# A change to a kernel

A Trainium2 kernel in raw Bass for eight cores. Each change is traced through the code before it is run; then its result is given, and at the end why.

## The inputs

From the reference program:

~~~python
D_MODEL = 1024
BATCH = 8
SEQ = 2048
DEPTH = 1
D_MIX = D_MODEL
N_DN_HEADS = 4
DN_HEAD_DIM = 128
D_DN = N_DN_HEADS * DN_HEAD_DIM
D_SC = D_MIX - D_DN
DN_CONV = 4
SC_CONV = 3
CHUNK = 64
D_FF = 4 * D_MODEL
EPS = 1e-6
D_IN = 4 * D_DN + 2 * N_DN_HEADS + 3 * D_SC
SPLIT_OFFSETS = (3 * D_DN, 4 * D_DN, 4 * D_DN + N_DN_HEADS, 4 * D_DN + 2 * N_DN_HEADS,
                 4 * D_DN + 2 * N_DN_HEADS + D_SC, 4 * D_DN + 2 * N_DN_HEADS + 2 * D_SC)
def setup_inputs(seed: int = 0) -> dict:
    key = jax.random.key(seed)
    ks = jax.random.split(key, 20)
    L, D = DEPTH, D_MODEL
    def nrm(k, shape, scale):
        return jax.random.normal(k, shape, jnp.float32) * scale
    def gain(k, shape):
        return 1.0 + 0.02 * jax.random.normal(k, shape, jnp.float32)
    dt = jnp.exp(jax.random.uniform(ks[9], (L, N_DN_HEADS), jnp.float32,
                                    float(np.log(1e-3)), float(np.log(1e-1))))
    return {
        "x": jax.random.normal(ks[0], (BATCH, SEQ, D), jnp.float32),
        "c": jax.random.normal(ks[1], (BATCH, D), jnp.float32),
        "w_ada": nrm(ks[2], (L, D, 6 * D), 0.5 * D ** -0.5),
        "b_ada": nrm(ks[3], (L, 6 * D), 0.01),
        "pre_mix_norm_w": gain(ks[4], (L, D)),
        "post_mix_norm_w": gain(ks[5], (L, D)),
        "w_in": nrm(ks[6], (L, D, D_IN), D ** -0.5),
        "dn_conv_w": nrm(ks[7], (L, DN_CONV, 3 * D_DN), DN_CONV ** -0.5),
        "dn_a_log": jnp.log(jax.random.uniform(ks[8], (L, N_DN_HEADS), jnp.float32, 1.0, 16.0)),
        "dn_dt_bias": dt + jnp.log(-jnp.expm1(-dt)),
        "dn_norm_w": gain(ks[10], (L, DN_HEAD_DIM)),
        "sc_conv_w": nrm(ks[11], (L, SC_CONV, D_SC), SC_CONV ** -0.5),
        "w_out": nrm(ks[12], (L, D_MIX, D), D_MIX ** -0.5),
        "pre_ffn_norm_w": gain(ks[13], (L, D)),
        "post_ffn_norm_w": gain(ks[14], (L, D)),
        "w_ff1": nrm(ks[15], (L, D, D_FF), D ** -0.5),
        "w_ff2": nrm(ks[16], (L, D_FF, D), D_FF ** -0.5),
    }
~~~

## The kernel

This version passes the check below. Parts that the changes do not touch are left out, as marked.

~~~python
import contextlib
import numpy as np
import ml_dtypes
import concourse.bass as bass
import concourse.mybir as mybir
from concourse.bass_utils import run_bass_kernel_spmd
F32 = mybir.dt.float32
BF16 = mybir.dt.bfloat16
ALU = mybir.AluOpType
AF = mybir.ActivationFunctionType
NCORES = 8
SEQ = 2048
D = 1024
DIN = 3592
NH = 4
DH = 128
DFF = 4096
EPS = 1e-6
NT = SEQ // 128
GT = 4
NGR = NT // GT
GTOK = GT * 128
NEG = -1e9
WIN_C0 = [0, 512, 1024, 1536, 2056, 2568, 3080]
WIN_Q, WIN_Z, WIN_B, WIN_C, WIN_H = 0, 3, 4, 5, 6
GATE_C0 = 2048
TB = 2
NG = NT // TB
NHS = 8
NBLK = NG * 4
NPRE = 4
NACC = 3
DN_STEPS = 25
def v4(ap):
    return ap.rearrange("p (h n) -> p h n", h=4)
def bc_inner(col4):
    return col4.unsqueeze(2).to_broadcast([128, 4, 128])
def bc_mid(m):
    return m.unsqueeze(1).to_broadcast([128, 4, 128])
class Ticks:
    def __init__(self):
        self.parts = [{}, {}, {}]
        self.now = 0
        self.small = set()
    def room(self, lag):
        while any(self.now + lag + d in self.small for d in (-1, 0, 1)):
            lag += 1
        self.small.add(self.now + lag)
        return lag
    def put(self, part, lag, step):
        self.parts[part].setdefault(self.now + lag, []).append(step)
    def listed(self):
        end = max(max(p) for p in self.parts if p) + 1
        return [s for n in range(end) for p in self.parts for s in p.get(n, [])]
def spread(items, a, b):
    return [(a + (b - a) * (i + 0.5) / len(items), it) for i, it in enumerate(items)]
def order_a():
    tk = Ticks()
    def half(kind, idx, part, second):
        tk.put(0, 0, (kind, idx, part, second))
        if not second:
            return
        if kind == "q":
            g, c = idx // 12, idx % 12
            tk.put(1, 0, ("q", idx, 0, 2))
            for j in range(3):
                tk.put(1, 1 + j, ("q", idx, 0, 3 + j))
            tk.put(1, 4, ("q", idx, 0, 6))
            tk.put(1, 5, ("q", idx, 0, 7))
            if c < 8 and c % 2 == 1:
                tk.put(1, 6, ("ssq", g * 4 + c // 2, 0, 0))
                tk.put(1, tk.room(7), ("ssq", g * 4 + c // 2, 0, 1))
            if c == 7:
                for k in range(3):
                    tk.put(1, 10 + k, ("gb", g, 0, k))
                lag = tk.room(13)
                for k in range(3):
                    tk.put(1, lag + k, ("gb", g, 0, 3 + k))
        elif kind == "z":
            tk.put(1, 0, ("z", idx, 0, 2))
            tk.put(1, 0, ("z", idx, 0, 3))
        elif kind == "sc":
            tk.put(1, 0, ("sc", idx, part, 2))
            if part == 1:
                for j in range(3):
                    tk.put(1, 1 + j, ("sc", idx, 1, 3 + j))
        elif kind == "op":
            tk.put(1, 0, ("op", idx, part, 2))
    def ln_group(g, at, gap):
        for p in range(2):
            t0 = g * GT + 2 * p
            base = at + p * 4 * gap
            for a in range(2):
                for k in range(3):
                    tk.put(1, base + a * gap + k, ("ln", t0 + a, 0, k))
            tk.put(1, base + 2 * gap + 2, ("ht", t0 // 2, 0, 0))
            tk.put(0, base + 2 * gap + 3, ("ht", t0 // 2, 0, 1))
    delta = sorted([(t * DN_STEPS / 2.0 + k, t, k) for t in range(NT) for k in range(DN_STEPS)])
    ln_group(0, 0, 3)
    tk.now += 22
    at, ready, cur = 0, [], None
    for r in range(NGR + 1):
        more = r < NGR
        units = []
        if more:
            tk.put(0, 0, ("gates", r, 0, 0))
            tk.small.add(tk.now)
            units += spread([("q", r * 12 + c, 0) for c in range(12)], 0, 0.85)
        if r > 0:
            ss = []
            for i in range(4 * r - 4, 4 * r):
                ss += [("sc", i, 0), ("sc", i, 1), ("z", i, 0), ("sc", i, 2)]
            units += spread(ss, 0, 0.9)
        units = [it for _, it in sorted(units)]
        if r + 1 < NGR:
            ln_group(r + 1, 2, 6 if r > 0 else 3)
        ada = [("ada", j, 0, 0) for j in range(4, 12)] if r == 1 else []
# ... lines 118 to 123 left out
        while units or cur or at < n_dn or ada or side or (ready and not more):
# ... lines 125 to 127 left out
                cur = None
            else:
                late = any(u[0] == "sc" for u in units)
                due = [x for x in ready if x[0] <= tk.now and not (x[1][1] // GT == r - 1 and (late or n < 54))]
                if due and (not units or (n // 2) % 4 == 3):
                    cur = due[0][1]
                    ready.remove(due[0])
                elif units:
                    cur = units.pop(0)
                if cur:
                    half(*cur, 0)
            if ada and n % 4 == 2:
                tk.put(1, tk.room(0), ada.pop(0))
            if side and n >= 6 and not (units and side[0][0][1] > 0):
                for step in side.pop(0):
# ... lines 143 to 173 left out
OA = order_a()
OB = order_b()
RING = {}
# ... lines 177 to 179 left out
RING_USER = {n: key for key, n in RING.items()}
RING_DONE = {}
# ... lines 182 to 185 left out
PRE_USE = {}
# ... lines 187 to 189 left out
PRE_USER = {n: key for key, n in PRE_USE.items()}
ACC_USE = {}
# ... lines 192 to 194 left out
ACC_USER = {n: key for key, n in ACC_USE.items()}
T0_USE = [(_s[0], _s[1]) for _s in OA if (_s[0] == "ht" and _s[3] == 0) or (_s[0] == "dn" and _s[3] == 24) or (_s[0] == "lnb" and _s[3] == 7 and _s[1] % 2 == 0)]
T1_USE = [(_s[0], _s[1]) for _s in OA if (_s[0] == "ht" and _s[3] == 0) or (_s[0] == "dn" and _s[3] == 2) or (_s[0] == "lnb" and _s[3] == 7 and _s[1] % 2 == 0)]
SM_AT = {}
# ... lines 199 to 201 left out
PE_MARKS = ["gr", "tr", "mk", "kk", "qk", "x0"]
# ... lines 203 to 205 left out
ACT_MARKS = ["egr", "DT", "X0"]
# ... lines 207 to 209 left out
DVE_MARKS = ["vk", "qke", "BT", "att", "W0"] + ["Y%d" % _k for _k in range(1, 7)] + ["r", "S", "ov", "on", "onz"]
POOL_MARKS = ["grep", "dg", "pw"]
PE_AT = {m: i + 1 for i, m in enumerate(PE_MARKS)}
ACT_AT = {m: i + 1 for i, m in enumerate(ACT_MARKS)}
DVE_AT = {m: i + 1 for i, m in enumerate(DVE_MARKS)}
POOL_AT = {m: i + 1 for i, m in enumerate(POOL_MARKS)}
PD_FILLS = ["gr", "kk", "qk", "x0"]
# ... lines 217 to 219 left out
PD_FREED = {"gr": ("act", "DT"), "kk": ("dve", "BT"), "qk": ("dve", "att"), "x0": ("act", "X0"),
            "s1": ("dve", "r"), "pr": ("act", "vn"), "o": ("dve", "on"), "s3": ("dve", "S")}
for _k in range(1, 7):
    PD_FREED.update({"y%d" % _k: ("dve", "Y%d" % _k), "x%d" % _k: ("act", "X%d" % _k), "w%d" % _k: ("act", "W%d" % _k)})
PD_NO = {m: i for i, m in enumerate(PD_FILLS)}
FF_AT = [next(s for s in OA if s[0] == "dn" and s[1:] == (15, 0, 0)), [s for s in OA if s[0] == "sc" and s[2:] == (2, 2)][-1]]
def build_program():
    nc = bass.Bass("TRN2", target_bir_lowering=False)
    def din(name, shape, dt=F32):
        return nc.dram_tensor(name, list(shape), dt, kind="ExternalInput").ap()
    x_d = din("x", [SEQ, D])
    ccol_d = din("ccol", [128, 8])
    wada_d = din("w_ada", [D, 6 * D]).rearrange("(kc p) n -> p kc n", p=128)
# ... lines 233 to 238 left out
    win_d = din("w_in", [D, DIN]).rearrange("(kc p) n -> p kc n", p=128)
# ... lines 240 to 250 left out
    out_d = nc.dram_tensor("out", [SEQ, D], F32, kind="ExternalOutput").ap()
    st = contextlib.ExitStack()
    with st:
        TOTAL = 212736
        arena_t = st.enter_context(nc.sbuf_tensor("arena", [128, TOTAL // 2], BF16))
        class Arena:
            def __init__(self, base, size):
                self.base, self.size, self.cur = base, size, 0
            def alloc(self, nbytes, dt=BF16):
                nbytes = (nbytes + 15) // 16 * 16
                assert self.cur + nbytes <= self.size, (self.cur, nbytes, self.size)
                off = self.base + self.cur
                self.cur += nbytes
                ap = arena_t[:, off // 2:(off + nbytes) // 2]
                return ap.bitcast(F32) if dt == F32 else ap
        P_SZ, R1_SZ, R3_SZ, A_SZ = 16 * 1024, 64 * 1024, 34 * 1024, 64 * 1024
        BS_SZ = TOTAL - (P_SZ + R1_SZ + R3_SZ + A_SZ)
        R1_BASE, R3_BASE, A_BASE, BS_BASE = P_SZ, P_SZ + R1_SZ, P_SZ + R1_SZ + R3_SZ, P_SZ + R1_SZ + R3_SZ + A_SZ
        AP_ = Arena(0, P_SZ)
        R1 = arena_t[:, R1_BASE // 2:R3_BASE // 2]
        R3 = arena_t[:, R3_BASE // 2:A_BASE // 2]
        RA = arena_t[:, A_BASE // 2:BS_BASE // 2]
        WIN_BYTES = 8 * DIN * 2
        A1t = Arena(R1_BASE + WIN_BYTES, R1_SZ - WIN_BYTES)
        AA = Arena(A_BASE, A_SZ)
        ABw = Arena(BS_BASE, 16 * 1024)
        ABt = Arena(BS_BASE + 16 * 1024, 12 * 1024)
        ABs = Arena(BS_BASE + 28 * 1024, BS_SZ - 28 * 1024)
        pbanks = [st.enter_context(nc.psum_tensor("pb%d" % i, [128, 512], F32)) for i in range(6)]
        pbanks = [t[:, :] for t in pbanks]
        ptbs = [st.enter_context(nc.psum_tensor("ptb%d" % i, [128, 1024], BF16)) for i in range(2)]
        ptbs = [t[:, :] for t in ptbs]
        PD = [pbanks[2:4], pbanks[4:6]]
# ... lines 284 to 307 left out
        ysq = AP_.alloc(128, F32)
        win_s = [R1[:, i * 4096:(i + 1) * 4096].rearrange("p (k n) -> p k n", k=8) for i in range(7)]
        wgate_s = R1[:, 7 * 4096:7 * 4096 + 64].rearrange("p (k n) -> p k n", k=8)
        wout_s = ABw.alloc(16 * 1024).rearrange("p (k n) -> p k n", k=8)
        bst = Arena(BS_BASE, 2048).alloc(2048, F32)
        wst = [R3[:, i * 4096:(i + 1) * 4096].rearrange("p (k n) -> p k n", k=8) for i in range(4)]
        o17 = R3.rearrange("p (k n) -> p k n", k=8)
        ocatT = o17[:, :, 128:128 + SEQ]
        yT = o17[:, :, 0:SEQ]
        qkvT = [AA.alloc(12 * GTOK * 2).rearrange("p (c n) -> p c n", c=12)]
        hT3 = AA.alloc(8 * GTOK * 2).rearrange("p (k n) -> p k n", k=8)
        hTs = [ocatT[:, :, (g + 1) * GTOK:(g + 2) * GTOK] for g in range(NGR - 1)] + [hT3]
        wst2 = hT3
        PREB = (GTOK + 3) * 4
        PRE = [AA.alloc(PREB, F32) for _ in range(2)]
        ACC = [AA.alloc(GTOK * 4, F32) for _ in range(2)]
        qkvT.append(AA.alloc(12 * GTOK * 2).rearrange("p (c n) -> p c n", c=12))
        Sst = AA.alloc(2048, F32)
        XN = [ABt.alloc(2048) for _ in range(2)]
        xin = ABt.alloc(4096, F32)
# ... lines 328 to 331 left out
        SQ = SQ_r.rearrange("p (c n) -> p c n", c=2)
        gx, ax, ss = A1t.alloc(128, F32), A1t.alloc(128, F32), A1t.alloc(128, F32)
        Lk, GG = A1t.alloc(64, F32), A1t.alloc(128, F32)
        class Group:
            def __init__(self):
                self.gl, self.vks = ABs.alloc(128, F32), ABs.alloc(128, F32)
                self.bd, self.egl, self.qeps = ABs.alloc(64, F32), ABs.alloc(64, F32), ABs.alloc(64, F32)
        GRP = [Group(), Group()]
        halo = ABs.alloc(12 * 3 * 4, F32).rearrange("p (c j) -> p c j", c=12)
        halo2 = ABs.alloc(4 * 2 * 4, F32).rearrange("p (c j) -> p c j", c=4)
        SCOL = [ABs.alloc(16, F32) for _ in range(4)]
# ... lines 343 to 354 left out
                self.kdec, self.vtok = self.vk[:, 0:512], self.vk[:, 512:1024]
                self.Y = ay.alloc(1024)
                self.oc = ABs.alloc(48, F32)
        DNS = [Set(AA, AA), Set(AA, A1t)]
        ff1_s = [R1[:, i * 4096:(i + 1) * 4096].rearrange("p (k n) -> p k n", k=8) for i in range(8)]
        ff2_s = RA.rearrange("p (k n) -> p k n", k=32)
        AB2 = Arena(BS_BASE, 28 * 1024)
        XB = [None, None, AB2.alloc(4096, F32), AB2.alloc(4096, F32)]
        hidT = [AB2.alloc(NHS * TB * 128 * 2).rearrange("p (k n) -> p k n", k=NHS) for _ in range(2)]
        XB[0], XB[1] = AB2.alloc(4096, F32), AB2.alloc(4096, F32)
        RT = [AB2.alloc(2048, F32) for _ in range(2)]
        BCL = [ABs.alloc(16, F32) for _ in range(2)]
        BCE = [ABs.alloc(16, F32) for _ in range(2)]
        XN2 = [SQ_r, ACC[2].bitcast(BF16), early.bitcast(BF16)]
        ETM = [crep_r.bitcast(F32), masks_r.bitcast(F32)]
        def xn2_of(t):
            return XN2[min(t, 2)]
        def sem(name):
            return st.enter_context(nc.semaphore(name))
        const_in = [sem("const_in%d" % i) for i in range(12)]
        ones_set = sem("ones_set")
        cact_act = sem("cact_act")
        cact_dve = sem("cact_dve")
        coef_pool = sem("coef_pool")
        wst_in = [sem("wst_in%d" % i) for i in range(4)]
        wst2_in = sem("wst2_in")
        bst_in = [sem("bst_in%d" % i) for i in range(2)]
        ada_dve = sem("ada_dve")
        win_in = [sem("win_in%d" % i) for i in range(7)]
        gate_in = sem("gate_in")
        wout_in = [sem("wout_in%d" % i) for i in range(2)]
        wout_rdy = sem("wout_rdy")
        ring_pe = sem("ring_pe")
        sm_act = sem("sm_act")
        xin_in = sem("xin_in")
        ln_act = sem("ln_act")
        ln_pool = sem("ln_pool")
        ht_pe = sem("ht_pe")
# ... lines 393 to 433 left out
        ADA_POS = {0: 1, 1: 0, 3: 3, 4: 2}
        ADA_INC = {0: 1, 1: 2, 2: 2, 3: 1, 4: 2, 5: 2}
        ada_after = np.cumsum([ADA_INC[j // 2] for j in range(12)]).tolist()
        BST_USE = {j: i for i, j in enumerate([4, 5, 10, 11])}
        GBP, GBA = 11, 6
        def ring_done(kind, idx, part):
            return RING_DONE[(kind, idx, part)]
        def ring_bank(kind, idx, part):
            return pbanks[RING[(kind, idx, part)] % 2]
        def pre_of(kind, idx):
            return PRE[PRE_USE[(kind, idx)] % NPRE]
        def acc_of(kind, idx):
            return ACC[ACC_USE[(kind, idx)] % NACC]
        def mark(sems, table, size, t, m):
            return sems[t % 2], t // 2 * size + table[m]
        def pe_mark(t, m):
            return mark(d_pe, PE_AT, len(PE_MARKS), t, m)
        def act_mark(t, m):
            return mark(d_act, ACT_AT, len(ACT_MARKS), t, m)
        def dve_mark(t, m):
            return mark(d_dve, DVE_AT, len(DVE_MARKS), t, m)
        def pool_mark(t, m):
            return mark(d_pool, POOL_AT, len(POOL_MARKS), t, m)
        def set_bank(t, m):
            return PD[t % 2][(t // 2 * len(PD_FILLS) + PD_NO[m]) % 2]
        def heads():
            return [slice(h * 128, (h + 1) * 128) for h in range(NH)]
        def pre_free(eng, kind, idx):
            n = PRE_USE[(kind, idx)]
            if n < NPRE:
                return
            was, j = PRE_USER[n - NPRE]
            if was == "q":
                eng.wait_ge(qk_dve, j + 1)
                eng.wait_ge(halo_saved, j + 1)
            elif was == "z":
                eng.wait_ge(zg_dve, j + 1)
            else:
                eng.wait_ge(sc_conv1, j + 1)
                eng.wait_ge(halo2_saved, j + 1)
        def acc_free(eng, kind, idx):
            n = ACC_USE[(kind, idx)]
            if n < NACC:
                return
            was, j = ACC_USER[n - NACC]
            if was == "q":
                eng.wait_ge(qk_dve, j + 1)
            else:
                eng.wait_ge(sc_dve, j + 1)
        def old_group(eng, g, m):
            if g >= 2:
                for t in (4 * (g - 2) + 2, 4 * (g - 2) + 3):
                    eng.wait_ge(*dve_mark(t, m))
        def pe_program(pe):
            def fill(kind, idx, part):
# ... lines 489 to 497 left out
                elif was == "sc":
                    pe.wait_ge((sc_act, sc_ch, sc_dve)[at], j + 1)
                elif was == "op":
                    pe.wait_ge(yo_dve, 2 * j + at + 1)
                elif was == "ada":
                    pe.wait_ge(ada_dve, ada_after[j])
                else:
                    pe.wait_ge(sm_act, SM_AT[(was, j)])
                return pbanks[n % 2]
            def ada(j, ps):
                stg = wst[j] if j < 4 else wst2
                if j < 4:
                    pe.wait_ge(wst_in[j], 16)
                else:
                    pe.wait_ge(wst2_in, 16 * (j - 3))
                if j // 2 in (2, 5):
                    for kc in range(8):
                        i = pe.matmul(ps, lhsT=crep[:, kc, :], rhs=stg[:, kc, :], start=(kc == 0), stop=(kc == 7))
                else:
                    for fb in range(4):
                        for kc in range(8):
                            i = pe.matmul(ps[:, fb:fb + 1], lhsT=stg[:, kc, fb * 128:(fb + 1) * 128], rhs=cactb[:, kc:kc + 1],
                                          start=(kc == 0), stop=(kc == 7))
                i.then_inc(ring_pe, 1)
            def t_free(uses, n, act_side):
                if n == 0:
                    return
                was, j = uses[n - 1]
                if was == "ht":
                    pe.wait_ge(hT_act if act_side else hT_dve, 4 * (j + 1))
                elif was == "dn":
                    pe.wait_ge(*(act_mark(j, "oc") if act_side else dve_mark(j, "vk")))
                else:
                    pe.wait_ge(h2_act if act_side else h2_dve, 4)
            def lnb(t):
                pe.wait_ge(lb_act, 2 * t + 2)
                if t >= 2:
                    pe.wait_ge(h2_act, 4 * (t // 2))
                    pe.wait_ge(h2_dve, 4 * (t // 2))
                elif t == 0:
                    t_free(T0_USE, T0_USE.index(("lnb", 0)), True)
                    t_free(T1_USE, T1_USE.index(("lnb", 0)), False)
                for kc in range(8):
                    at = (kc % 4) * 256 + t % 2 * 128
                    i = pe.transpose(ptbs[kc // 4][:, at:at + 128], xn2_of(t)[:, kc * 128:(kc + 1) * 128], ident)
                i.then_inc(lb_pe, 1)
            pe.wait_ge(cact_dve, 13)
            pe.wait_ge(const_in[0], 16)
            for j in range(4):
                if j >= 2:
                    pe.wait_ge(ada_dve, ada_after[j - 2])
                ada(j, pbanks[j % 2])
            for kind, idx, part, step in OA:
                if kind == "ht" and step == 0:
                    pe.wait_ge(ln_act, 4 * idx + 4)
                    t_free(T0_USE, T0_USE.index(("ht", idx)), True)
                    t_free(T1_USE, T1_USE.index(("ht", idx)), False)
                    for a in range(2):
# ... lines 556 to 621 left out
                    def bank(m):
                        n = t // 2 * len(PD_FILLS) + PD_NO[m]
                        if n >= 2:
                            r0, was = divmod(n - 2, len(PD_FILLS))
                            eng, at = PD_FREED[PD_FILLS[was]]
                            pe.wait_ge(*(act_mark if eng == "act" else dve_mark)(2 * r0 + t % 2, at))
                        elif t < 2:
                            pe.wait_ge(ada_dve, ada_after[3])
                        return set_bank(t, m)
# ... lines 631 to 762 left out
        def act_program(act):
# ... lines 764 to 767 left out
            def lnb(t, k):
                xb, xn2 = XB[t % 4], xn2_of(t)
                bc = BCL[t % 2]
                if k == 4:
                    act.wait_ge(lb_dve, 5 * t + 5)
                    act.activation(out=xn2, in_=xb, func=AF.Square, accum_out=bc[:, 2:3]).then_inc(lb_act, 1)
                elif k == 6:
                    act.wait_ge(lb_pool, 4 * t + 4)
                    act.activation(out=xn2, in_=xb, func=AF.Identity, scale=bc[:, 3:4]).then_inc(lb_act, 1)
            def h2(g):
                act.wait_ge(lb_pe, TB * (g + 1))
                for kc in range(4):
                    act.activation(out=yT[:, kc, g * 256:(g + 1) * 256], in_=ptbs[0][:, kc * 256:(kc + 1) * 256], func=AF.Identity,
                                   bias=modc[:, 3, kc:kc + 1], scale=modc[:, 2, kc:kc + 1]).then_inc(h2_act, 1)
            for kind, idx, part, step in OA:
                if kind == "ln":
                    sc, xn = SCOL[idx % 4], XN[idx % 2]
                    if step == 0:
                        act.wait_ge(xin_in, 16 * (idx + 1))
                        if idx >= 2:
                            act.wait_ge(ht_pe, idx // 2)
                        act.activation(out=xn, in_=xin, func=AF.Square, accum_out=sc[:, 0:1]).then_inc(ln_act, 1)
                    elif step == 2:
                        act.wait_ge(ln_pool, 2 * idx + 2)
                        act.activation(out=xn, in_=xin, func=AF.Identity, scale=sc[:, 1:2]).then_inc(ln_act, 1)
                elif kind == "ht" and step == 1:
                    g = idx // 2
                    act.wait_ge(ht_pe, idx + 1)
# ... lines 796 to 827 left out
                elif kind == "gb":
                    G = GRP[idx % 2]
# ... lines 830 to 929 left out
        def dve_program(dve):
# ... lines 931 to 947 left out
            def ada(j, ps):
                vec, half = j // 2, j % 2
                had = ada_after[j] - ADA_INC[vec]
                dve.wait_ge(ring_pe, j + 1 if j < 4 else ring_done("ada", j, 0))
                if vec in (2, 5):
                    Gs = (Gm if vec == 2 else Gf)[:, half * 512:(half + 1) * 512]
                    u = BST_USE[j]
                    dve.wait_ge(bst_in[0], 16 * (u + 1))
                    dve.wait_ge(bst_in[1], 16 * (u + 1))
                    dve.tensor_tensor(out=Gs, in0=ps, in1=Gs, op=ALU.add).then_inc(ada_dve, 1)
                    dve.wait_ge(ada_dve, had + 1)
                    dve.tensor_tensor(out=Gs, in0=Gs, in1=bst, op=ALU.mult).then_inc(ada_dve, 1)
                else:
                    ci = ADA_POS[vec]
                    if j == 0:
                        for i in (9, 10, 11):
                            dve.wait_ge(const_in[i], 16)
                    dst = modc[:, ci, half * 4:(half + 1) * 4]
                    dve.tensor_tensor(out=dst, in0=ps[:, 0:4], in1=badac[:, vec, half * 4:(half + 1) * 4], op=ALU.add).then_inc(ada_dve, 1)
                    if vec in (1, 4):
                        wn = wnc[:, 0 if vec == 1 else 1, half * 4:(half + 1) * 4]
                        dve.wait_ge(ada_dve, had + 1)
                        dve.scalar_tensor_tensor(out=dst, in0=dst, scalar=1.0, in1=wn, op0=ALU.add, op1=ALU.mult).then_inc(ada_dve, 1)
# ... lines 971 to 994 left out
            def h2(g):
                dve.wait_ge(lb_pe, TB * (g + 1))
                for kc in range(4, 8):
                    dve.tensor_scalar(out=yT[:, kc, g * 256:(g + 1) * 256], in0=ptbs[1][:, (kc - 4) * 256:(kc - 3) * 256],
                                      scalar1=modc[:, 2, kc:kc + 1], scalar2=modc[:, 3, kc:kc + 1], op0=ALU.mult, op1=ALU.add).then_inc(h2_dve, 1)
            for j in range(4):
                ada(j, pbanks[j % 2])
            for kind, idx, part, step in OA:
# ... lines 1003 to 1044 left out
                elif kind == "sc" and step >= 2:
# ... lines 1046 to 1051 left out
                            dve.tensor_tensor(out=pre[:, 3:3 + GTOK], in0=ring_bank("sc", idx, 1), in1=pre[:, 3:3 + GTOK], op=ALU.mult).then_inc(sc_ch, 1)
# ... lines 1053 to 1061 left out
                    elif part == 2:
                        dve.wait_ge(ring_pe, ring_done(kind, idx, part))
                        dve.wait_ge(sc_conv1, idx + 1)
                        dve.tensor_tensor(out=ocatT[:, 4 + c, g * GTOK:(g + 1) * GTOK], in0=ring_bank("sc", idx, 2), in1=acc_of("sc", idx), op=ALU.mult).then_inc(sc_dve, 1)
                elif kind == "op":
                    if step == 0 and idx == 0 and part == 0:
                        for i in range(2):
                            dve.wait_ge(wout_in[i], 16)
                            dve.wait_ge(const_in[3], 16)
                            dve.tensor_scalar(out=wout_s[:, 0:4, i * 512:(i + 1) * 512], in0=wout_s[:, 0:4, i * 512:(i + 1) * 512], scalar1=nwc, scalar2=0.5, op0=ALU.mult, op1=ALU.mult).then_inc(wout_rdy, 1)
                    elif step == 2:
                        u = 2 * idx + part
                        dve.wait_ge(yo_act, u + 1)
                        dve.tensor_copy(out=yT[:, part * 4:(part + 1) * 4, idx * 128:(idx + 1) * 128], in_=v4(ring_bank("op", idx, part))).then_inc(yo_dve, 1)
# ... lines 1076 to 1102 left out
                        dve.tensor_tensor(out=B.att, in0=set_bank(t, "qk"), in1=B.DT, op=ALU.mult).then_inc(inc, 1)
# ... lines 1104 to 1165 left out
                            dve.wait_ge(ep_dve, 5 * t + 2 + nh)
                            dve.tensor_tensor(out=xb[:, hs], in0=xb[:, hs], in1=ETM[nh], op=ALU.add).then_inc(ep_dve, 1)
        def pool_program(pool):
            pool.memset(nhalf, -0.5).then_inc(coef_pool, 1)
            pool.memset(sgn8[:, 0:4], 1.0).then_inc(coef_pool, 1)
            pool.memset(sgn8[:, 4:8], -1.0).then_inc(coef_pool, 1)
            pool.memset(bias8[:, 4:8], 0.0).then_inc(coef_pool, 1)
            pool.memset(coef8[:, 4:8], -1.0).then_inc(coef_pool, 1)
            pool.memset(halo, 0.0).then_inc(halo_set, 1)
            pool.memset(halo2, 0.0).then_inc(halo_set, 1)
            pool.memset(Sst, 0.0).then_inc(s_set, 1)
            pool.memset(Sbf, 0.0).then_inc(s_set, 1)
            for j in range(4):
                pool.dma_start(out=wst[j], in_=wada_d[:, :, j * 512:(j + 1) * 512]).then_inc(wst_in[j], 16)
            pool.dma_start(out=wgate_s, in_=win_d[:, :, GATE_C0:GATE_C0 + 8]).then_inc(gate_in, 16)
            for i in (0, 1, 2, WIN_Z, WIN_C, WIN_H, WIN_B):
                pool.dma_start(out=win_s[i], in_=win_d[:, :, WIN_C0[i]:WIN_C0[i] + 512]).then_inc(win_in[i], 16)
            pool.dma_start(out=wst2, in_=wada_d[:, :, 4 * 512:5 * 512]).then_inc(wst2_in, 16)
            pool.wait_ge(const_in[4], 16)
            pool.tensor_copy(out=bias8[:, 0:4], in_=dtb).then_inc(coef_pool, 1)
            pool.wait_ge(cact_dve, 1)
            pool.tensor_copy(out=coef8[:, 0:4], in_=negA).then_inc(coef_pool, 1)
            pool.wait_ge(coef_pool, 7)
            pool.wait_ge(halo_set, 2)
            def root(out, in_, scale, shift, done, before):
                pool.tensor_scalar(out=out, in0=in_, scalar1=scale, scalar2=shift, op0=ALU.mult, op1=ALU.add).then_inc(done, 1)
                pool.wait_ge(done, before + 1)
                pool.tensor_tensor(out=out, in0=out, in1=nhalf[:, 0:1], op=ALU.pow).then_inc(done, 1)
            def lnb(t, k):
                bc = BCL[t % 2]
                if k == 1:
                    pool.wait_ge(lb_dve, 5 * t + 1)
                    root(bc[:, 1:2], bc[:, 0:1], 1.0 / D, EPS, lb_pool, 4 * t)
                elif k == 5:
                    pool.wait_ge(lb_act, 2 * t + 1)
                    root(bc[:, 3:4], bc[:, 2:3], 1.0 / D, EPS, lb_pool, 4 * t + 2)
            def load_ff1(i):
                pool.dma_start(out=ff1_s[i], in_=wff1_d[:, :, i * 512:(i + 1) * 512]).then_inc(ff1_in[i], 16)
            def load_ff2(i):
                pool.dma_start(out=ff2_s[:, i * 4:(i + 1) * 4, :], in_=wff2_d[:, i * 4:(i + 1) * 4, :]).then_inc(ff2_in[i], 16)
            for kind, idx, part, step in OA:
# ... lines 1207 to 1225 left out
                    pool.tensor_copy(out=pre_of("sc", idx)[:, 1:3], in_=halo2[:, c, :]).then_inc(pre2_head, 1)
# ... lines 1227 to 1229 left out
                    pool.tensor_copy(out=halo2[:, idx % 4, :], in_=pre_of("sc", idx)[:, GTOK + 1:GTOK + 3]).then_inc(halo2_saved, 1)
                elif kind == "gb":
                    G = GRP[idx % 2]
# ... lines 1233 to 1265 left out
                        pool.wait_ge(gb_pool, g0 + 10)
                        pool.tensor_tensor(out=Lk, in0=G.bd, in1=GG[:, 16:32], op=ALU.add).then_inc(gb_pool, 1)
                elif kind == "ada":
                    if idx < 11:
                        pool.wait_ge(ring_pe, ring_done("ada", idx, 0))
                        pool.dma_start(out=wst2, in_=wada_d[:, :, (idx + 1) * 512:(idx + 2) * 512]).then_inc(wst2_in, 16)
                    else:
                        pool.wait_ge(ada_dve, ada_after[11])
                        for i in range(2):
                            pool.dma_start(out=wout_s[:, :, i * 512:(i + 1) * 512], in_=wout_d[:, :, i * 512:(i + 1) * 512]).then_inc(wout_in[i], 16)
                elif kind == "lnb":
                    lnb(idx, step)
                elif kind == "dn":
                    t, g = idx, idx // GT
                    B, G, inc = DNS[t % 2], GRP[g % 2], d_pool[t % 2]
                    if step == 0:
                        pool.wait_ge(gb_pool, GBP * g + 7)
                        if t >= 2:
                            pool.wait_ge(*pe_mark(t - 2, "s3"))
                        pool.tensor_copy(out=v4(B.grep), in_=bc_inner(G.gl[:, t % GT * 8:t % GT * 8 + 4])).then_inc(inc, 1)
                    elif step == 4:
                        pool.wait_ge(*dve_mark(t, "BT"))
                        pool.affine_select(out=v4(B.BT), in_=v4(B.BT), pattern=[[0, 4], [1, 128]], compare_op=ALU.not_equal, fill=-1.0, base=0, channel_multiplier=-1).then_inc(inc, 1)
                    elif step == 22:
                        pool.wait_ge(*dve_mark(t, "ov"))
                        pool.tensor_tensor(out=B.oc[:, 8:12], in0=B.oc[:, 4:8], in1=nhalf, op=ALU.pow).then_inc(inc, 1)
                if (kind, idx, part, step) == FF_AT[0]:
                    pool.wait_ge(ring_pe, ring_done("q", 12 * NGR - 1, 0))
                    for i in range(3):
                        load_ff1(i)
                elif (kind, idx, part, step) == FF_AT[1]:
                    pool.wait_ge(sc_dve, 4 * NGR)
                    pool.wait_ge(zg_dve, NT)
                    pool.wait_ge(halo2_saved, 4 * NGR)
                    for t in range(NT - 8, NT - 4):
                        pool.wait_ge(*pe_mark(t, "qk"))
                        pool.wait_ge(*dve_mark(t, "qke"))
                    for i in (3, 4, 5, 6):
                        load_ff1(i)
                    for i in range(3):
                        load_ff2(i)
            for t in (NT - 2, NT - 1):
                pool.wait_ge(*dve_mark(t, "onz"))
                pool.wait_ge(*act_mark(t, "oc"))
            pool.wait_ge(lb_pe, TB)
            load_ff1(7)
            for i in range(3, 8):
                load_ff2(i)
            for kind, i0, i1, i2 in OB:
                if kind == "lnb":
# ... lines 1316 to 1321 left out
        def sp_program(sp):
            loads = [(ident, identb_d), (tri, tri_d), (masks, masks_d), (nwc, nw_d), (dtb, dtb_d.partition_broadcast(128)),
                     (alog, alog_d.partition_broadcast(128)), (ccol, ccol_d), (cwt, cw_d), (scwt, scw_d), (badac, badac_d), (wnc[:, 0, :], wprec_d), (wnc[:, 1, :], wpreffnc_d)]
            for i, (dst, src) in enumerate(loads):
                sp.dma_start(out=dst, in_=src).then_inc(const_in[i], 16)
            def load_b(j):
                vec, half = j // 2, j % 2
                cols = slice(half * 512, (half + 1) * 512)
                sp.dma_start(out=(Gm if vec == 2 else Gf)[:, cols], in_=bada_d[j * 512:(j + 1) * 512].partition_broadcast(128)).then_inc(bst_in[0], 16)
                sp.dma_start(out=bst, in_=(wpost_d if vec == 2 else wpostffn_d)[cols].partition_broadcast(128)).then_inc(bst_in[1], 16)
            for kind, idx, part, step in OA:
                if kind == "ln" and step == 0:
                    if idx >= 1:
                        sp.wait_ge(ln_act, 2 * idx)
                    sp.dma_start(out=xin, in_=x_d[idx * 128:(idx + 1) * 128, :]).then_inc(xin_in, 16)
                    if idx == 3:
                        load_b(4)
                elif kind == "ada" and idx in (4, 5, 10):
                    sp.wait_ge(ada_dve, ada_after[idx])
                    load_b({4: 5, 5: 10, 10: 11}[idx])
            sp.wait_ge(ln_act, 2 * NT)
            sp.wait_ge(ht_pe, NT // 2)
            for t in range(4):
                if t == 2:
                    sp.wait_ge(ring_pe, ring_done("op", NT - 1, 1))
                sp.dma_start(out=XB[t], in_=x_d[t * 128:(t + 1) * 128, :]).then_inc(xb_in[t], 16)
            for t in range(NT):
                sp.wait_ge(ep_dve, 5 * (t + 1))
                sp.dma_start(out=out_d[t * 128:(t + 1) * 128, :], in_=XB[t % 4]).then_inc(out_done[t % 4], 16)
                if t + 4 < NT:
                    sp.wait_ge(out_done[t % 4], 16 * (t // 4 + 1))
                    sp.dma_start(out=XB[t % 4], in_=x_d[(t + 4) * 128:(t + 5) * 128, :]).then_inc(xb_in[t % 4], 16)
            for i in range(4):
                sp.wait_ge(out_done[i], 16 * (NT // 4))
# ... lines 1356 to 1399 left out
def kernel(**inputs):
    nc = build_program()
    in_maps = make_in_maps(**inputs)
    res = run_bass_kernel_spmd(nc, in_maps, core_ids=list(range(NCORES)))
    return np.stack([np.asarray(r["out"], dtype=np.float32) for r in res.results], axis=0)
~~~

## The check

Each version is built for the chip and then run in the instruction-level simulator with its race detector on. The run must end, and the outputs must be finite and agree with the reference within bounds. A version can fail by a data race, a semaphore race, a deadlock, NaN or inf, wrong values, a read of memory that it has not written, or a refusal by the build. The simulator fills memory that was never written with NaN and refuses most reads of bytes that still belong to an earlier tile.

## Change 1, to the kernel above

~~~diff
--- before.py
+++ after.py
@@ -86,6 +86,7 @@
                     tk.put(1, 1 + j, ("sc", idx, 1, 3 + j))
         elif kind == "op":
             tk.put(1, 0, ("op", idx, part, 2))
+            tk.put(1, 1, ("op", idx, part, 3))
     def ln_group(g, at, gap):
         for p in range(2):
             t0 = g * GT + 2 * p
@@ -95,12 +96,19 @@
                     tk.put(1, base + a * gap + k, ("ln", t0 + a, 0, k))
             tk.put(1, base + 2 * gap + 2, ("ht", t0 // 2, 0, 0))
             tk.put(0, base + 2 * gap + 3, ("ht", t0 // 2, 0, 1))
-    delta = sorted([(t * DN_STEPS / 2.0 + k, t, k) for t in range(NT) for k in range(DN_STEPS)])
+    def place(t, k):
+        if t == NT - 3:
+            return t * DN_STEPS / 2.0 + k * 0.72
+        if t == NT - 1:
+            return t * DN_STEPS / 2.0 - 6.5 + k * 0.8
+        return t * DN_STEPS / 2.0 + k
+    delta = sorted([(place(t, k), t, k) for t in range(NT) for k in range(DN_STEPS)])
     ln_group(0, 0, 3)
     tk.now += 22
-    at, ready, cur = 0, [], None
+    at, ready, cur, since = 0, [], None, 0
     for r in range(NGR + 1):
         more = r < NGR
+        tk.now += 1
         units = []
         if more:
             tk.put(0, 0, ("gates", r, 0, 0))
@@ -128,15 +136,15 @@
                 cur = None
             else:
                 late = any(u[0] == "sc" for u in units)
-                due = [x for x in ready if x[0] <= tk.now and not (x[1][1] // GT == r - 1 and (late or n < 54))]
-                if due and (not units or (n // 2) % 4 == 3):
-                    cur = due[0][1]
+                due = [x for x in ready if x[0] <= tk.now and not (x[1][1] // GT == r - 1 and (late or r == 1))]
+                if due and (not units or since >= 3) and not any(tk.now + d in tk.small for d in range(3)):
+                    cur, since = due[0][1], 0
                     ready.remove(due[0])
                 elif units:
-                    cur = units.pop(0)
+                    cur, since = units.pop(0), since + 1
                 if cur:
                     half(*cur, 0)
-            if ada and n % 4 == 2:
+            if ada and n % 7 == 4:
                 tk.put(1, tk.room(0), ada.pop(0))
             if side and n >= 6 and not (units and side[0][0][1] > 0):
                 for step in side.pop(0):
@@ -222,7 +230,7 @@
 for _k in range(1, 7):
     PD_FREED.update({"y%d" % _k: ("dve", "Y%d" % _k), "x%d" % _k: ("act", "X%d" % _k), "w%d" % _k: ("act", "W%d" % _k)})
 PD_NO = {m: i for i, m in enumerate(PD_FILLS)}
-FF_AT = [next(s for s in OA if s[0] == "dn" and s[1:] == (15, 0, 0)), [s for s in OA if s[0] == "sc" and s[2:] == (2, 2)][-1]]
+FF_AT = [("sc", NT - GT, 0, 2), ("z", NT - GT, 0, 2), [s for s in OA if s[0] == "sc" and s[2:] == (2, 2)][-1], ("dn", NT - 1, 0, 8)]
 def build_program():
     nc = bass.Bass("TRN2", target_bir_lowering=False)
     def din(name, shape, dt=F32):
@@ -308,7 +316,8 @@
         ysq = AP_.alloc(128, F32)
         win_s = [R1[:, i * 4096:(i + 1) * 4096].rearrange("p (k n) -> p k n", k=8) for i in range(7)]
         wgate_s = R1[:, 7 * 4096:7 * 4096 + 64].rearrange("p (k n) -> p k n", k=8)
-        wout_s = ABw.alloc(16 * 1024).rearrange("p (k n) -> p k n", k=8)
+        wout_r = ABw.alloc(16 * 1024)
+        wout_s = wout_r.rearrange("p (k n) -> p k n", k=8)
         bst = Arena(BS_BASE, 2048).alloc(2048, F32)
         wst = [R3[:, i * 4096:(i + 1) * 4096].rearrange("p (k n) -> p k n", k=8) for i in range(4)]
         o17 = R3.rearrange("p (k n) -> p k n", k=8)
@@ -317,11 +326,13 @@
         qkvT = [AA.alloc(12 * GTOK * 2).rearrange("p (c n) -> p c n", c=12)]
         hT3 = AA.alloc(8 * GTOK * 2).rearrange("p (k n) -> p k n", k=8)
         hTs = [ocatT[:, :, (g + 1) * GTOK:(g + 2) * GTOK] for g in range(NGR - 1)] + [hT3]
-        wst2 = hT3
+        wst2 = [hT3, wout_r[:, 4096:8192].rearrange("p (k n) -> p k n", k=8)]
+        xin2 = wout_r[:, 2048:4096].bitcast(F32)
         PREB = (GTOK + 3) * 4
         PRE = [AA.alloc(PREB, F32) for _ in range(2)]
         ACC = [AA.alloc(GTOK * 4, F32) for _ in range(2)]
-        qkvT.append(AA.alloc(12 * GTOK * 2).rearrange("p (c n) -> p c n", c=12))
+        late_r = AA.alloc(12 * GTOK * 2)
+        qkvT.append(late_r.rearrange("p (c n) -> p c n", c=12))
         Sst = AA.alloc(2048, F32)
         XN = [ABt.alloc(2048) for _ in range(2)]
         xin = ABt.alloc(4096, F32)
@@ -355,7 +366,13 @@
                 self.kdec, self.vtok = self.vk[:, 0:512], self.vk[:, 512:1024]
                 self.Y = ay.alloc(1024)
                 self.oc = ABs.alloc(48, F32)
+        set_base = A_BASE + AA.cur
         DNS = [Set(AA, AA), Set(AA, A1t)]
+        XE = [late_r[:, i * 2048:(i + 1) * 2048].bitcast(F32) for i in range(3)]
+        XE += [Arena(set_base + i * 4096, 4096).alloc(4096, F32) for i in range(5)]
+        assert set_base + 5 * 4096 <= A_BASE + AA.cur
+        def x_of(t):
+            return XE[t] if t < 8 else xin2 if t in (9, 11) else xin
         ff1_s = [R1[:, i * 4096:(i + 1) * 4096].rearrange("p (k n) -> p k n", k=8) for i in range(8)]
         ff2_s = RA.rearrange("p (k n) -> p k n", k=32)
         AB2 = Arena(BS_BASE, 28 * 1024)
@@ -377,7 +394,7 @@
         cact_dve = sem("cact_dve")
         coef_pool = sem("coef_pool")
         wst_in = [sem("wst_in%d" % i) for i in range(4)]
-        wst2_in = sem("wst2_in")
+        wst2_in = [sem("wst2_in%d" % i) for i in range(2)]
         bst_in = [sem("bst_in%d" % i) for i in range(2)]
         ada_dve = sem("ada_dve")
         win_in = [sem("win_in%d" % i) for i in range(7)]
@@ -386,7 +403,8 @@
         wout_rdy = sem("wout_rdy")
         ring_pe = sem("ring_pe")
         sm_act = sem("sm_act")
-        xin_in = sem("xin_in")
+        xe_in = [sem("xe_in%d" % i) for i in range(4)]
+        xin_in = [sem("xin_in%d" % i) for i in range(2)]
         ln_act = sem("ln_act")
         ln_pool = sem("ln_pool")
         ht_pe = sem("ht_pe")
@@ -456,6 +474,13 @@
             return mark(d_pool, POOL_AT, len(POOL_MARKS), t, m)
         def set_bank(t, m):
             return PD[t % 2][(t // 2 * len(PD_FILLS) + PD_NO[m]) % 2]
+        def x_landed(eng, t):
+            if t < 8:
+                eng.wait_ge(xe_in[t // 2], 32)
+            elif t in (9, 11):
+                eng.wait_ge(xin_in[1], 16 * (t // 2 - 3))
+            else:
+                eng.wait_ge(xin_in[0], 16 * (t // 2 - 3 if t < 12 else t - 9))
         def heads():
             return [slice(h * 128, (h + 1) * 128) for h in range(NH)]
         def pre_free(eng, kind, idx):
@@ -505,11 +530,11 @@
                     pe.wait_ge(sm_act, SM_AT[(was, j)])
                 return pbanks[n % 2]
             def ada(j, ps):
-                stg = wst[j] if j < 4 else wst2
+                stg = wst[j] if j < 4 else wst2[j % 2]
                 if j < 4:
                     pe.wait_ge(wst_in[j], 16)
                 else:
-                    pe.wait_ge(wst2_in, 16 * (j - 3))
+                    pe.wait_ge(wst2_in[j % 2], 16 * (j // 2 - 1))
                 if j // 2 in (2, 5):
                     for kc in range(8):
                         i = pe.matmul(ps, lhsT=crep[:, kc, :], rhs=stg[:, kc, :], start=(kc == 0), stop=(kc == 7))
@@ -542,13 +567,14 @@
                     i = pe.transpose(ptbs[kc // 4][:, at:at + 128], xn2_of(t)[:, kc * 128:(kc + 1) * 128], ident)
                 i.then_inc(lb_pe, 1)
             pe.wait_ge(cact_dve, 13)
-            pe.wait_ge(const_in[0], 16)
             for j in range(4):
                 if j >= 2:
                     pe.wait_ge(ada_dve, ada_after[j - 2])
                 ada(j, pbanks[j % 2])
             for kind, idx, part, step in OA:
                 if kind == "ht" and step == 0:
+                    if idx == 0:
+                        pe.wait_ge(const_in[0], 16)
                     pe.wait_ge(ln_act, 4 * idx + 4)
                     t_free(T0_USE, T0_USE.index(("ht", idx)), True)
                     t_free(T1_USE, T1_USE.index(("ht", idx)), False)
@@ -783,13 +809,13 @@
                 if kind == "ln":
                     sc, xn = SCOL[idx % 4], XN[idx % 2]
                     if step == 0:
-                        act.wait_ge(xin_in, 16 * (idx + 1))
+                        x_landed(act, idx)
                         if idx >= 2:
                             act.wait_ge(ht_pe, idx // 2)
-                        act.activation(out=xn, in_=xin, func=AF.Square, accum_out=sc[:, 0:1]).then_inc(ln_act, 1)
+                        act.activation(out=xn, in_=x_of(idx), func=AF.Square, accum_out=sc[:, 0:1]).then_inc(ln_act, 1)
                     elif step == 2:
                         act.wait_ge(ln_pool, 2 * idx + 2)
-                        act.activation(out=xn, in_=xin, func=AF.Identity, scale=sc[:, 1:2]).then_inc(ln_act, 1)
+                        act.activation(out=xn, in_=x_of(idx), func=AF.Identity, scale=sc[:, 1:2]).then_inc(ln_act, 1)
                 elif kind == "ht" and step == 1:
                     g = idx // 2
                     act.wait_ge(ht_pe, idx + 1)
@@ -1069,7 +1095,7 @@
                             dve.wait_ge(wout_in[i], 16)
                             dve.wait_ge(const_in[3], 16)
                             dve.tensor_scalar(out=wout_s[:, 0:4, i * 512:(i + 1) * 512], in0=wout_s[:, 0:4, i * 512:(i + 1) * 512], scalar1=nwc, scalar2=0.5, op0=ALU.mult, op1=ALU.mult).then_inc(wout_rdy, 1)
-                    elif step == 2:
+                    elif step == 3:
                         u = 2 * idx + part
                         dve.wait_ge(yo_act, u + 1)
                         dve.tensor_copy(out=yT[:, part * 4:(part + 1) * 4, idx * 128:(idx + 1) * 128], in_=v4(ring_bank("op", idx, part))).then_inc(yo_dve, 1)
@@ -1166,6 +1192,13 @@
                             dve.wait_ge(ep_dve, 5 * t + 2 + nh)
                             dve.tensor_tensor(out=xb[:, hs], in0=xb[:, hs], in1=ETM[nh], op=ALU.add).then_inc(ep_dve, 1)
         def pool_program(pool):
+            for j in range(4):
+                pool.dma_start(out=wst[j], in_=wada_d[:, :, j * 512:(j + 1) * 512]).then_inc(wst_in[j], 16)
+            pool.dma_start(out=wgate_s, in_=win_d[:, :, GATE_C0:GATE_C0 + 8]).then_inc(gate_in, 16)
+            for i in (0, 1, 2, WIN_Z, WIN_C, WIN_H, WIN_B):
+                pool.dma_start(out=win_s[i], in_=win_d[:, :, WIN_C0[i]:WIN_C0[i] + 512]).then_inc(win_in[i], 16)
+            for j in (4, 5):
+                pool.dma_start(out=wst2[j % 2], in_=wada_d[:, :, j * 512:(j + 1) * 512]).then_inc(wst2_in[j % 2], 16)
             pool.memset(nhalf, -0.5).then_inc(coef_pool, 1)
             pool.memset(sgn8[:, 0:4], 1.0).then_inc(coef_pool, 1)
             pool.memset(sgn8[:, 4:8], -1.0).then_inc(coef_pool, 1)
@@ -1175,12 +1208,6 @@
             pool.memset(halo2, 0.0).then_inc(halo_set, 1)
             pool.memset(Sst, 0.0).then_inc(s_set, 1)
             pool.memset(Sbf, 0.0).then_inc(s_set, 1)
-            for j in range(4):
-                pool.dma_start(out=wst[j], in_=wada_d[:, :, j * 512:(j + 1) * 512]).then_inc(wst_in[j], 16)
-            pool.dma_start(out=wgate_s, in_=win_d[:, :, GATE_C0:GATE_C0 + 8]).then_inc(gate_in, 16)
-            for i in (0, 1, 2, WIN_Z, WIN_C, WIN_H, WIN_B):
-                pool.dma_start(out=win_s[i], in_=win_d[:, :, WIN_C0[i]:WIN_C0[i] + 512]).then_inc(win_in[i], 16)
-            pool.dma_start(out=wst2, in_=wada_d[:, :, 4 * 512:5 * 512]).then_inc(wst2_in, 16)
             pool.wait_ge(const_in[4], 16)
             pool.tensor_copy(out=bias8[:, 0:4], in_=dtb).then_inc(coef_pool, 1)
             pool.wait_ge(cact_dve, 1)
@@ -1266,11 +1293,12 @@
                         pool.wait_ge(gb_pool, g0 + 10)
                         pool.tensor_tensor(out=Lk, in0=G.bd, in1=GG[:, 16:32], op=ALU.add).then_inc(gb_pool, 1)
                 elif kind == "ada":
-                    if idx < 11:
+                    if idx < 10:
                         pool.wait_ge(ring_pe, ring_done("ada", idx, 0))
-                        pool.dma_start(out=wst2, in_=wada_d[:, :, (idx + 1) * 512:(idx + 2) * 512]).then_inc(wst2_in, 16)
-                    else:
+                        pool.dma_start(out=wst2[idx % 2], in_=wada_d[:, :, (idx + 2) * 512:(idx + 3) * 512]).then_inc(wst2_in[idx % 2], 16)
+                    elif idx == 11:
                         pool.wait_ge(ada_dve, ada_after[11])
+                        pool.wait_ge(ln_act, 2 * 12)
                         for i in range(2):
                             pool.dma_start(out=wout_s[:, :, i * 512:(i + 1) * 512], in_=wout_d[:, :, i * 512:(i + 1) * 512]).then_inc(wout_in[i], 16)
                 elif kind == "lnb":
@@ -1282,6 +1310,8 @@
                         pool.wait_ge(gb_pool, GBP * g + 7)
                         if t >= 2:
                             pool.wait_ge(*pe_mark(t - 2, "s3"))
+                        else:
+                            pool.wait_ge(ln_act, 2 * 8)
                         pool.tensor_copy(out=v4(B.grep), in_=bc_inner(G.gl[:, t % GT * 8:t % GT * 8 + 4])).then_inc(inc, 1)
                     elif step == 4:
                         pool.wait_ge(*dve_mark(t, "BT"))
@@ -1294,22 +1324,31 @@
                     for i in range(3):
                         load_ff1(i)
                 elif (kind, idx, part, step) == FF_AT[1]:
+                    for t in range(NT - 8, NT - 4):
+                        pool.wait_ge(*pe_mark(t, "qk"))
+                        pool.wait_ge(*dve_mark(t, "qke"))
+                    load_ff2(0)
+                elif (kind, idx, part, step) == FF_AT[2]:
                     pool.wait_ge(sc_dve, 4 * NGR)
                     pool.wait_ge(zg_dve, NT)
                     pool.wait_ge(halo2_saved, 4 * NGR)
-                    for t in range(NT - 8, NT - 4):
+                    load_ff1(3)
+                    load_ff2(1)
+                    load_ff1(4)
+                    load_ff1(5)
+                    load_ff2(2)
+                    load_ff1(6)
+                elif (kind, idx, part, step) == FF_AT[3]:
+                    for t in range(NT - 4, NT):
                         pool.wait_ge(*pe_mark(t, "qk"))
                         pool.wait_ge(*dve_mark(t, "qke"))
-                    for i in (3, 4, 5, 6):
-                        load_ff1(i)
-                    for i in range(3):
-                        load_ff2(i)
+                    load_ff2(3)
             for t in (NT - 2, NT - 1):
                 pool.wait_ge(*dve_mark(t, "onz"))
                 pool.wait_ge(*act_mark(t, "oc"))
             pool.wait_ge(lb_pe, TB)
             load_ff1(7)
-            for i in range(3, 8):
+            for i in range(4, 8):
                 load_ff2(i)
             for kind, i0, i1, i2 in OB:
                 if kind == "lnb":
@@ -1322,8 +1361,18 @@
         def sp_program(sp):
             loads = [(ident, identb_d), (tri, tri_d), (masks, masks_d), (nwc, nw_d), (dtb, dtb_d.partition_broadcast(128)),
                      (alog, alog_d.partition_broadcast(128)), (ccol, ccol_d), (cwt, cw_d), (scwt, scw_d), (badac, badac_d), (wnc[:, 0, :], wprec_d), (wnc[:, 1, :], wpreffnc_d)]
-            for i, (dst, src) in enumerate(loads):
-                sp.dma_start(out=dst, in_=src).then_inc(const_in[i], 16)
+            def load_x(t, signal):
+                sp.dma_start(out=x_of(t), in_=x_d[t * 128:(t + 1) * 128, :]).then_inc(signal, 16)
+            for i in (6, 5, 9, 10, 11, 0):
+                sp.dma_start(out=loads[i][0], in_=loads[i][1]).then_inc(const_in[i], 16)
+            for t in range(4):
+                load_x(t, xe_in[t // 2])
+            for i in (7, 4, 1, 3, 8, 2):
+                sp.dma_start(out=loads[i][0], in_=loads[i][1]).then_inc(const_in[i], 16)
+            for t in range(4, 8):
+                load_x(t, xe_in[t // 2])
+            load_x(8, xin_in[0])
+            load_x(9, xin_in[1])
             def load_b(j):
                 vec, half = j // 2, j % 2
                 cols = slice(half * 512, (half + 1) * 512)
@@ -1331,11 +1380,11 @@
                 sp.dma_start(out=bst, in_=(wpost_d if vec == 2 else wpostffn_d)[cols].partition_broadcast(128)).then_inc(bst_in[1], 16)
             for kind, idx, part, step in OA:
                 if kind == "ln" and step == 0:
-                    if idx >= 1:
-                        sp.wait_ge(ln_act, 2 * idx)
-                    sp.dma_start(out=xin, in_=x_d[idx * 128:(idx + 1) * 128, :]).then_inc(xin_in, 16)
                     if idx == 3:
                         load_b(4)
+                    if idx >= 10:
+                        sp.wait_ge(ln_act, 2 * (idx if idx >= 13 else idx - 1))
+                        load_x(idx, xin_in[1 if idx == 11 else 0])
                 elif kind == "ada" and idx in (4, 5, 10):
                     sp.wait_ge(ada_dve, ada_after[idx])
                     load_b({4: 5, 5: 10, 10: 11}[idx])
~~~

### Trace

1. The diff, in order.
- `order_a`: `op` gains step 3. `place` shifts chunks 13 and 15. `since` replaces `n % 4`, one extra tick per round, op starts avoid `tk.small`, ada spacing is 7.
- `FF_AT`: four anchors instead of two.
- `wout_r` is named. `wst2` becomes two buffers. `xin2`, `late_r`, `XE`, `x_of` are new.
- `wst2_in` and `xin_in` become pairs; `xe_in` has four.
- PE: ada staging, and `const_in[0]` wait moves to `ht` 0. ACT: x source. DVE: op copy at step 3.
- Pool: DMAs precede memsets; ada refill distance 2; `wout` load and first `grep` gain waits; FF loads are split.
- SP: constants reordered, x tiles 0 to 9 loaded up front.

2. Bytes of the aliases. AA: `qkvT[0]` 0..12288, `hT3` ..20480, two PRE of 2064 bytes ..24608, two ACC ..28704, `late_r` ..40992, `Sst` ..43040. `XE[0..2]` take 3 x 4096 = 12288, all of `late_r`. `XE[3..7]` take 20480 bytes from `set_base`. The assert bounds them by AA's end; the Set sizes are left out, so that total cannot be formed. In `wout_r`: `bst` 0..2048, `xin2` 4096..8192, `wst2[1]` 8192..16384. These are disjoint.

3. Can `qkvT[1]` be written over `XE[0..2]` before ACT reads them? Its first content is group 1. Group 1's projections need `ht` 2, and PE waits `ln_act, 4 * idx + 4` = 12 there, so tiles 0 to 5 have been normalised. Closed.

4. Can the Set tiles be written over unread `XE[3..7]`? Pool's first `grep` for t = 0, 1 now has `pool.wait_ge(ln_act, 2 * 8)`, covering tiles 0 to 7. The first PE mark of a chunk, `gr`, follows `grep`, and the later marks descend from it.
Can that wait deadlock Pool, which also computes `ln` step 1? In round 0, tile 7's step 2 is at lag 2 + 12 + 3 + 2 = 19. The q unit c = 7 ends at tick 15 of the round and its `gb` work starts at 25. Chunk 0 waits on `gb_pool`, so it must be listed later than tile 7. No cycle.

5. x semaphores. `xe_in[i]` receives two DMAs and is awaited only at 32, their sum, so a partial count cannot satisfy it. `xin_in[0]` receives tiles 8, 10, 12, 13, 14, 15; the waits are 16, 32, 48, 64, 80, 96 by `t // 2 - 3` or `t - 9`. `xin_in[1]` receives 9 and 11; waits 16, 32. Reloads: tile 10 waits `ln_act` 18 (tile 8 done), 11 waits 20 (9 done), 12 waits 22 (10 done), 13 waits 26 (12 done), 15 waits 30. Each DMA into a shared slot is issued after its predecessor was consumed, which is the one-in-flight discipline that the Trainium skill's DMA page asks for on a shared semaphore.

6. Ada staging. Initial loads are j = 4 and 5; the refill after idx 4..9 fetches 6..11. PE waits 16 * (j // 2 - 1): 16 for 4 and 5, 32 for 6 and 7, 64 for 10 and 11. Refills follow `ring_done("ada", idx, 0)`, so the reader has finished. Buffer parity matches. Round 1 has 28 units, 56 ticks; the eight ada steps fall at n = 4..53, and the loop also continues while `ada` holds.

7. Overwrites after staging. `hT3` is read by ada 10 at the latest, in round 1. The writers of `hT3` wait `ht_pe` from round 2 transposes, later on PE; the Trainium skill's TensorE page states that matmuls complete in program order. The `wout` load waits `ada_after[11]` (last reads of `bst` and `wst2[1]`) and `ln_act` 24 (tiles 9 and 11 in `xin2`). Group 2's tiles are listed by about lag 34 of round 1, before ada 11. Closed without a cycle.

8. Start order. Pool's DMAs had no waits before and touch R1, R3, `hT3` and `wout_r`; the printed memset targets are other buffers. Every constant keeps its own semaphore. `ident` first serves `ht` 0, where `const_in[0]` is now awaited. `load_b(4)` loses its `ln_act` wait; `bst` has no earlier user, and the place of `Gm` is left out.

9. Op at step 3. `yo_act` comes from ACT at step 2, whose handler is left out. Could a small fill put PE behind its own release? Take op as fill n ending at tick T, an ada at T as n+1, the next unit at T+1 as n+2. PE waits `yo_dve`; DVE first serves the ada, which PE has already run, then op step 3. None of that needs fill n+2. Closed.
Group order: `due[0]` stays the earliest, since chunk ends are 174, 179.78, 199 and 200.2 for 12 to 15. So `yT` columns still overwrite only rows already projected.

10. Does the compression make a state cycle? Chunk 13 starts at 162.5; step 16 is at 174.02, after chunk 12's last step at 174. Chunk 15 is at 181 + 0.8k against 175 + k: step 18 is 195.4, chunk 14's step 20 is 195 and step 21 is 196. The recurrence lies between the inverse and Pool's step 22. The exact steps of `s1`, `r`, `s3` and `S` are left out; a reversal needs one unseen assignment. Set reuse is safe: chunk 13 ends at 179.78, chunk 15 starts at 181, and `grep` still waits `s3` of t - 2.

11. FF loads. Anchors: `("sc", 12, 0, 2)` and `("z", 12, 0, 2)` exist, once each. `load_ff1(0..2)` waits the last q projection, the last reader of those slots. `load_ff2(0)` is RA 0..8192, inside `qkvT[0]`; it waits `qk` and `qke` of chunks 8 to 11. Is Pool blocked there with chunk 11's own step 4 still ahead? Group 2's q work ends in round 2 and z 12 is the third unit of round 4; `n_dn` is left out, so the printed lines show no such order.

12. `load_ff2(1)` and `(2)` cover 8192..24576 (`hT3`, PRE) after `sc_dve` 16, `zg_dve` 16, `halo2_saved` 16. `load_ff2(3)` covers 24576..32768: the end of PRE[1], both ACC (same waits earlier on Pool) and 4064 bytes of `qkvT[1]`, channels 0 to 3, the q rows of chunks 12 to 15, awaited through `qk` and `qke`. Step 8 follows Pool's step 4 for chunk 15, so Pool owes nothing to that wait. The tail becomes `range(4, 8)`; each ff2 piece loads once.

13. Weighing. No fault follows from the printed lines. The riskiest access is the early x loads over the Set tiles, closed by `pool.wait_ge(ln_act, 2 * 8)`. Residual risk lies in the chunk 14/15 order, the z 12 anchor, and the `XE` assert. The forecast is a pass.

Verdict before the run: it passes the check (chance of passing: 77 in 100).

### Result

The version passed the check. It also gave the right result on a Trainium2 chip.

## Why change 1 passed

A near version deadlocked:

~~~text
DeadlockException: Deadlock detected!
simulate(): machine quiescent with 5 timeline(s) still parked — deadlock:
  Core 0: PE waits for PL, PL waits for PE.
  Core 0: PE is stuck at I-4031 (EventSemaphore, just before kernel.py:658): d_pool1 (Sem182) is 17 and must be >= 19. PL I-13909 (TensorCopy, kernel.py:1312) would add 1, but comes 1 instruction after I-13908, where PL is stuck; 6 more instructions would add to it.
  Core 0: PL is stuck at I-13908 (EventSemaphore, just before kernel.py:1312): d_pe1 (Sem176) is 165 and must be >= 167. PE I-4036 (Matmult, kernel.py:658) would add 1, but comes 5 instructions after I-4031, where PE is stuck; 58 more instructions would add to it.
[cut]
~~~

From that version to this one (the hunks that bear on the fault; 5 others are left out):

~~~diff
--- before.py
+++ after.py
@@ -97,12 +97,17 @@
             tk.put(1, base + 2 * gap + 2, ("ht", t0 // 2, 0, 0))
             tk.put(0, base + 2 * gap + 3, ("ht", t0 // 2, 0, 1))
-    def place(t):
-        return t * DN_STEPS / 2.0 if t < NT - GT else (t - t % 2) * DN_STEPS / 2.0 + t % 2 * 7
-    delta = sorted([(place(t) + k, t, k) for t in range(NT) for k in range(DN_STEPS)])
+    def place(t, k):
+        if t == NT - 3:
+            return t * DN_STEPS / 2.0 + k * 0.72
+        if t == NT - 1:
+            return t * DN_STEPS / 2.0 - 6.5 + k * 0.8
+        return t * DN_STEPS / 2.0 + k
+    delta = sorted([(place(t, k), t, k) for t in range(NT) for k in range(DN_STEPS)])
     ln_group(0, 0, 3)
     tk.now += 22
-    at, ready, cur = 0, [], None
+    at, ready, cur, since = 0, [], None, 0
     for r in range(NGR + 1):
         more = r < NGR
+        tk.now += 1
         units = []
         if more:
~~~

The schedule could most easily have broken where two chunks share a set. Chunks 11 and 13 both use `DNS[1]`, and Pool's step 0 waits `pe_mark(t - 2, "s3")`. All engines follow the list `OA`, so PE must not meet chunk 13's `gr`, which needs that `grep`, before chunk 11's `s3`; listing chunk 13's first step after chunk 11's last is enough. `return t * DN_STEPS / 2.0 + k * 0.72` keeps this: chunk 13 starts at 162.5, and chunk 11's last step is at 137.5 + 24 = 161.5. Chunk 15 starts at 181, after chunk 13's end at 179.78.

The near version started chunk 13 at `(t - t % 2) * DN_STEPS / 2.0 + t % 2 * 7`, which is 150 + 7 = 157. Chunk 11 then still had steps up to 161.5 to run, Pool's step 22 at 159.5 among them.

The message fits. Three marks a chunk make `d_pool1` 15 after chunk 9. The value 17 is chunk 11 without its third mark, and 19 is chunk 13's `grep`. Pool stood before the `grep` TensorCopy, wanting `d_pe1` at 167. PE stood five instructions short of the Matmult adding to it, wanting that `grep`. The copy and six more increments are exactly chunk 11's last mark plus three each for chunks 13 and 15. The deciding rule comes from the code's waits and the message.

The trace in hindsight. The forecast was right. Step 10 came nearest. Its "Set reuse is safe" was argued only for chunks 13 and 15; the pair that deadlocked in the near version is 11 and 13, where 161.5 before 162.5 closes it. Step 13 left that pair out of its residual risks.

Step 12 is false in "8192..24576 (`hT3`, PRE)": bytes 8192..12288 are still `qkvT[0]`, channels 8 to 11; `hT3` starts at 12288.

Steps 2, 10 and 11 rested partly on left-out lines: the Set sizes, the steps of `s3` and `S`, and `n_dn`. The run settles the `XE` assert, the order of chunks 14 and 15, and the anchor `("z", NT - GT, 0, 2)` for this build.

To carry over. When a change moves chunks in a step order that several engines share, compare each chunk's first step with the last step of the chunk two earlier, which uses the same set and whose `s3` the first step awaits.
